# A change to a kernel

A Trainium2 kernel in raw Bass. Each change is traced through the code before it is run; then its result is given, and at the end why.

## The inputs

From the reference program:

~~~python
D_MODEL = 1024
BATCH = 1
SEQ = 512
DEPTH = 1
D_MIX = D_MODEL
N_MIXERS = 4
GROUP_W = D_MIX // N_MIXERS
HEAD_DIM = 64
N_HEADS_G = GROUP_W // HEAD_DIM
SSD_STATE = 128
SSD_CONV = 4
SSD_CHUNK = 128
RWKV_DECAY_LORA = 32
RWKV_A_LORA = 32
RWKV_GATE_LORA = 64
RWKV_GN_EPS = 64e-5
GLA_DK = GROUP_W // 2
GLA_HEAD_K = GLA_DK // N_HEADS_G
GLA_GATE_LORA = 16
GLA_GATE_TAU = 16.0
GLA_CHUNK = 64
MLSTM_CONV = 4
MLSTM_CHUNK = 64
N_EXPERTS = 32
TOP_K = 4
D_EXPERT = D_MODEL
SWIGLU_LIMIT = 7.0
SWIGLU_ALPHA = 1.702
EXPERT_BLOCK = 128
PLE_DIM = 256
DEEPNORM_ALPHA = (2 * DEPTH) ** 0.25
DEEPNORM_BETA = (8 * DEPTH) ** -0.25
LN_EPS = 1e-5
NORM_EPS = 1e-5
SSD_SPLITS = (GROUP_W, GROUP_W, SSD_STATE, SSD_STATE, N_HEADS_G)
RWKV_SPLITS = (GROUP_W, GROUP_W, GROUP_W, RWKV_DECAY_LORA, RWKV_A_LORA, RWKV_GATE_LORA)
GLA_SPLITS = (GLA_DK, GLA_DK, GROUP_W, GLA_GATE_LORA, GROUP_W)
MLSTM_SPLITS = (GROUP_W, GROUP_W, GROUP_W, N_HEADS_G, N_HEADS_G, GROUP_W)
DEPTH_2 = 2
def setup_inputs(seed=0):
    out = dict(first_inputs(seed))
    for name, value in second_inputs(seed + 1).items():
        if name != "x":
            out[name + "_2"] = value
    return out
def setup_inputs(seed=0):
    import zlib
    import numpy as np
    out = dict(_drawn_inputs(seed))
    spreads = {}
    factors = {'mlstm_i_b': 8.0,
     'da_lambda_2': 3.295,
     'da_norm_g_2': 21.443,
     'hg_lb_fwd_2': 8.0,
     'hg_lb_bwd_2': 8.0,
     'hg_norm_g_2': 29.585,
     'conv_b_2': 6.618,
     'mem_2': 3.163,
     'w_mem_kv_2': 3.192}
    for name, (base, spread) in spreads.items():
        noise = np.random.default_rng([zlib.crc32(name.encode()), seed]).standard_normal(out[name].shape)
        drawn = base * np.exp(spread * noise) if base else spread * noise
        out[name] = __import__('jax').numpy.asarray(drawn.astype(out[name].dtype))
    for name, factor in factors.items():
        out[name] = (out[name] * factor).astype(out[name].dtype)
    return out
~~~

## The kernel

This version passes the check below. Parts that the changes do not touch are left out, as marked.

~~~python
from contextlib import ExitStack, contextmanager
import numpy as np
import concourse.bass as bass
from concourse import mybir
F32 = mybir.dt.float32
I32 = mybir.dt.int32
F32R = mybir.dt.float32r
ALU = mybir.AluOpType
ACT = mybir.ActivationFunctionType
AX = mybir.AxisListType
P = 128
S = 512
NT = S // P
D = 1024
DT = D // P
# ... lines 16 to 18 left out
FT = FF // P
# ... lines 20 to 46 left out
def constants():
# ... lines 48 to 59 left out
    quad = (s // 4 == t // 4) & (s <= t)
# ... lines 61 to 136 left out
def stage(nc, *names):
    with ExitStack() as ctx:
        sems = [ctx.enter_context(nc.semaphore(n)) for n in names]
# ... lines 140 to 144 left out
def lasting(nc, *names):
    with ExitStack() as ctx:
        sems = [ctx.enter_context(nc.semaphore(n)) for n in names]
# ... lines 148 to 160 left out
    def all(self):
        self.eng.wait_ge(self.sem, self.n)
# ... lines 163 to 169 stand in the diff
    def ps(self, ctx, name, shape):
        self.made += 1
        return ctx.enter_context(self.nc.psum_tensor(f"{name}_{self.made}", shape, F32))
    def c(self, name, rows=P, part=None, width=P, base=0):
        held, (o, n) = (self.const, CONST[name]) if name in CONST else (self.first, FIRST[name])
        if part is not None:
            o, n = o + part * width, width
        return held[base:rows, o:o + n]
# ... lines 178 to 180 left out
def load(K, pairs):
    nc = K.nc
    with stage(nc, "loaded") as (block, loaded):
        @block.sync
        def _(sp):
            for dst, src in pairs:
                sp.dma_start(dst, src).then_inc(loaded, 16)
            sp.wait_ge(loaded, 16 * len(pairs))
SLOT = [2 * (h % 2) + h // 2 for h in range(H)]
def split(K, x, high, low):
    nc = K.nc
    with stage(nc, "high_ready", "low_ready") as (block, high_ready, low_ready):
        @block.scalar
        def _(act):
            for k in range(x.shape[1]):
                nc.scalar.activation(high[:, k, :], x[:, k, :], ACT.Copy).then_inc(high_ready, 1)
        @block.vector
        def _(dve):
            for k in range(x.shape[1]):
                dve.wait_ge(high_ready, k + 1)
                nc.vector.tensor_tensor(low[:, k, :], x[:, k, :], high[:, k, :], ALU.subtract).then_inc(low_ready, 1)
def project(K, w, n_tiles, kt, high, low, n, out, residual=None, alpha=1.0, ring=4):
# ... lines 203 to 205 left out
    with ExitStack() as ctx:
        raw = K.sb(ctx, "w_raw", [P, ring, kt * P])
        wh = K.sb(ctx, "w_high", [P, ring, kt * P], F32R)
        wl = K.sb(ctx, "w_low", [P, ring, kt * P], F32R)
        acc = K.ps(ctx, "acc", [P, ring, 512])
        with stage(nc, *[f"loaded{r}" for r in range(ring)], "high_ready", "low_ready", "product", "taken") as (block, *sems):
            loaded, (high_ready, low_ready, product, taken) = sems[:ring], sems[ring:]
            @block.sync
            def _(sp):
                for r in range(ring):
                    sp.dma_start(raw[:, r, :], w[r]).then_inc(loaded[r], 16)
                if rounds > 1:
                    with sp.Fori(1, rounds) as i:
                        for r in range(ring):
                            sp.wait_ge(low_ready, (i - 1) * ring + (r + 1))
                            sp.dma_start(raw[:, r, :], w[bass.ds(i * ring + r, 1), :, :].rearrange("a p k -> (a p) k")).then_inc(loaded[r], 16)
            @block.scalar
            def _(act):
                def round_of(i, first):
                    for r in range(ring):
# ... lines 226 to 228 left out
                        nc.scalar.activation(wh[:, r, :], raw[:, r, :], ACT.Copy).then_inc(high_ready, 1)
# ... lines 230 to 234 left out
            def _(dve):
# ... lines 236 to 244 left out
                def round_of(i, first):
                    for r in range(ring):
                        dve.wait_ge(high_ready, i * ring + (r + 1))
                        nc.vector.tensor_tensor(wl[:, r, :], raw[:, r, :], wh[:, r, :], ALU.subtract).then_inc(low_ready, 1)
# ... lines 249 to 258 left out
            def _(pe):
                def round_of(i, first):
                    for r in range(ring):
                        pe.wait_ge(high_ready, i * ring + (r + 1))
# ... lines 263 to 268 left out
                        pe.wait_ge(low_ready, i * ring + (r + 1))
# ... lines 270 to 278 left out
def parts_of(K, x, n=S):
    with ExitStack() as ctx:
        high = K.sb(ctx, "x_high", [P, x.shape[1], n], F32R)
        low = K.sb(ctx, "x_low", [P, x.shape[1], n], F32R)
        split(K, x, high, low)
        yield high, low
NORM_SEMS = ["x_mean", "x_centred", "x_squared", "x_var", "x_root", "x_inverse", "x_spread", "x_scaled", "x_biased",
             "x_high", "x_low"]
EARLY_SEMS = ["e_summed", "e_shift", "e_prepared", "e_centred", "e_squared"]
class Early:
    def __init__(self, K, x, m, mu, var, sq, sems):
        self.K, self.x, self.m, self.mu, self.var, self.sq = K, x, m, mu, var, sq
        self.summed, self.shift, self.prepared, self.centred, self.squared = sems
# ... lines 292 to 300 left out
        self.K.nc.tensor.matmul(self.mu, weight, total, start=True, stop=True).then_inc(self.shift, 1)
    def pe_start(self, pe):
        self.K.nc.tensor.matmul(self.var[:, 0:P], self.K.c("ones"), self.K.c("zeros"), start=True, stop=False)
    def pe_square(self, pe, j):
        pe.wait_ge(self.squared, j + 1)
        quarter_sums(self.K, self.var, self.sq(j))
    def pe_offset(self, pe, j):
        pe.wait_ge(self.centred, j + 1)
# ... lines 309 to 312 left out
    def dve_centre(self, dve, j):
        self.K.nc.vector.tensor_tensor(self.x[:, j, :], self.x[:, j, :], self.mu, ALU.subtract).then_inc(self.centred, 1)
# ... lines 315 to 326 stand in the diff
        mm = K.nc.tensor.matmul(out[32 * c:32 * c + 32, 0:P], weight, sq[:, c * P:(c + 1) * P], start=False, stop=stop)
    return mm
class Norm:
    def __init__(self, K, x, gain, bias, mu, spare, sq, root, sems, high=None, low=None):
        self.K, self.x, self.gain, self.bias, self.mu, self.spare, self.sq = K, x, gain, bias, mu, spare, sq
        self.root, self.high, self.low = root, high, low
        (self.mean_ready, self.centred, self.squared, self.var_ready, self.root_ready, self.inverse, self.spread,
         self.scaled, self.biased, self.high_ready, self.low_ready) = sems
# ... lines 335 to 349 left out
    def pe(self, pe):
        nc, K = self.K.nc, self.K
        nc.tensor.matmul(self.spare[:, 0:P], K.c("ones"), K.c("zeros"), start=True, stop=False)
        for j in range(DT):
            pe.wait_ge(self.squared, j + 1)
# ... lines 355 to 359 left out
    def pe_early(self, pe, last, offset):
        quarter_sums(self.K, self.spare, last)
        pe.wait_ge(self.mean_ready, 1)
        quarter_sums(self.K, self.spare, offset, self.K.c("minus128", P, 0, 1).to_broadcast([P, 32]), True).then_inc(self.var_ready, 1)
        self.pe_spread(pe)
    def pe_spread(self, pe):
        nc, K = self.K.nc, self.K
# ... lines 367 to 371 left out
    def act_squares(self, act):
        nc = self.K.nc
        for j in range(DT):
            act.wait_ge(self.centred, j + 1)
            nc.scalar.activation(self.sq(j), self.x[:, j, :], ACT.Square).then_inc(self.squared, 1)
        self.act_root(act)
    def act_root(self, act):
        nc = self.K.nc
        act.wait_ge(self.var_ready, 1)
        nc.scalar.activation(self.root, self.spare[:, 0:P], ACT.Sqrt, bias=self.K.c("eps", P, 0, 1)).then_inc(self.root_ready, 1)
    def act_results(self, act):
        nc = self.K.nc
        for j in range(DT):
# ... lines 385 to 387 left out
            else:
                nc.scalar.activation(self.high[:, j, :], self.x[:, j, :], ACT.Identity, bias=self.bias(j)).then_inc(self.high_ready, 1)
    def act_bias(self, act, j):
        act.wait_ge(self.low_ready, j + 1)
        self.K.nc.scalar.activation(self.x[:, j, :], self.x[:, j, :], ACT.Identity, bias=self.bias(j)).then_inc(self.biased, 1)
    def dve(self, dve, mean_made):
        nc, K, x = self.K.nc, self.K, self.x
        if not mean_made:
            dve.wait_ge(self.mean_ready, 1)
        for j in range(DT):
            nc.vector.tensor_tensor(x[:, j, :], x[:, j, :], self.mu, ALU.subtract).then_inc(self.centred, 1)
        dve.wait_ge(self.centred, DT)
# ... lines 400 to 402 left out
    def act_early(self, act, offset):
        self.K.nc.scalar.activation(offset, self.mu, ACT.Square).then_inc(self.mean_ready, 1)
        self.act_root(act)
    def dve_early(self, dve):
        nc, x = self.K.nc, self.x
        def centre(j):
            nc.vector.tensor_tensor(x[:, j, :], x[:, j, :], self.mu, ALU.subtract).then_inc(self.centred, 1)
# ... lines 410 to 434 left out
def last_norm(K, x, gain, bias, out):
    nc = K.nc
    with ExitStack() as ctx:
        sq = K.sb(ctx, "sq", [P, DT, S])
# ... lines 439 to 489 left out
        self.nc, self.a, self.mem, self.raw, self.wh, self.wl, self.out = K.nc, a, mem, raw, wh, wl, out
        self.high, self.low, self.count = K.mem_parts[:, 0, :, :], K.mem_parts[:, 1, :, :], 2 * MEM_TILES
    def signals(self, sems):
        self.mem_in, self.split_h, self.split_l = sems[0:3]
        self.loaded, (self.w_high, self.w_low, self.product, self.taken), self.stored = sems[3:5], sems[5:9], sems[9:11]
# ... lines 495 to 546 left out
def recurrences(K, U, gate_up, g, bonus, y, memory):
    nc = K.nc
    L = [slice(c * P, (c + 1) * P) for c in range(NT)]
# ... lines 550 to 555 left out
    with ExitStack() as ctx:
# ... lines 557 to 582 left out
        sq = K.sb(ctx, "sq", [P, 2, S])
# ... lines 584 to 1134 left out
def opening(K, a, x, y, U, lora, gate_up, g, bonus):
    nc = K.nc
    L = [slice(c * P, (c + 1) * P) for c in range(NT)]
# ... lines 1138 to 1142 left out
    with ExitStack() as c1:
        high = K.sb(c1, "x_high", [P, DT, S], F32R)
        low = K.sb(c1, "x_low", [P, DT, S], F32R)
        raw = K.sb(c1, "w_raw", [P, 2, D])
        wh = K.sb(c1, "w_high", [P, 2, D], F32R)
        wl = K.sb(c1, "w_low", [P, 2, D], F32R)
# ... lines 1149 to 1170 left out
        py, pz, pzt = ([G[:, 2 * f + i, :].rearrange("p (h t) -> p h t", t=P) for i in range(2)] for f in range(3))
# ... lines 1172 to 1178 left out
        def dst_of(n):
            src, dst, t = items[n]
# ... lines 1181 to 1188 left out
        with stage(nc, *names) as (block, *sems):
# ... lines 1190 to 1389 left out
            def _(act):
# ... lines 1391 to 1394 left out
                def high_part(n):
                    act.wait_ge(loaded[n % 2], 16 * (n // 2) + 16)
                    if n >= 2:
                        act.wait_ge(product, n - 1)
                    nc.scalar.activation(wh[:, n % 2, :], raw[:, n % 2, :], ACT.Copy).then_inc(high_ready, 1)
# ... lines 1400 to 1662 left out
def arrival(K, a, x, y, gates, kept, gain, bias):
    nc = K.nc
    with ExitStack() as ctx:
        high = K.sb(ctx, "y_high", [P, DT, S], F32R)
        low = K.sb(ctx, "y_low", [P, DT, S], F32R)
        raw = K.sb(ctx, "w_raw", [P, 3, D])
        wh = K.sb(ctx, "w_high", [P, 2, D], F32R)
        wl = K.sb(ctx, "w_low", [P, 2, D], F32R)
        xt = y[:, :, :].rearrange("p j s -> p (j s)").rearrange("p (j d) -> p j d", d=D)
        sq = K.sb(ctx, "sq", [P, DT, S])
# ... lines 1673 to 1693 left out
        spare = K.ps(ctx, "spare", [P, S])
# ... lines 1695 to 1699 left out
        with stage(nc, *names, *NORM_SEMS) as (block, *sems):
# ... lines 1701 to 1791 left out
            def _(act):
                def high_part(n):
                    act.wait_ge(loaded[n % 3], 16 * (n // 3) + 16)
                    if n >= 2:
                        act.wait_ge(product, n - 1)
                    nc.scalar.activation(wh[:, n % 2, :], raw[:, n % 3, :], ACT.Copy).then_inc(w_split_h, 1)
# ... lines 1798 to 1868 left out
CW = 2048
SLOTS = P
AHEAD = 2
RAW = 6
PARTS = 4
TRASH = S
ROWS = S + SLOTS
def mixture(K, a, x, gates, kept, gain, shift):
# ... lines 1877 to 1879 left out
    with ExitStack() as ctx:
# ... lines 1881 to 1883 left out
        spare = K.sb(ctx, "spare", [P, 1])
# ... lines 1885 to 1891 left out
        before = K.sb(ctx, "before", [P, NT - 1, EXPERTS])
# ... lines 1893 to 1895 left out
        with ExitStack() as held:
# ... lines 1897 to 1903 left out
            sg = K.sb(held, "sg", [P, 512])
# ... lines 1905 to 1907 left out
            wh = K.sb(held, "wh", [P, PARTS, CW], F32R)
            wl = K.sb(held, "wl", [P, PARTS, CW], F32R)
            raw = K.sb(held, "raw", [P, RAW, CW])
# ... lines 1911 to 1920 left out
        late = sg[:, 0:P].rearrange("p (j e) -> p j e", j=NT)
        with stage(nc, *[f"loaded{r}" for r in range(RAW)], "mask_ready", "placed", "few_ready", "number_ready", "g_high", "copied", "gates_turned",
# ... lines 1923 to 2096 left out
            def _(act):
                def high_part(e, m, first):
                    act.wait_ge(loaded[m % RAW], e * (CHUNKS // RAW * 16) + (16 * (m // RAW) + 16))
                    if not (first and m < PARTS):
                        act.wait_ge(used, e * CHUNKS + (m - PARTS + 1))
                    nc.scalar.activation(wh[:, m % PARTS, :], raw[:, m % RAW, :], ACT.Copy).then_inc(w_high, 1)
# ... lines 2103 to 2272 left out
        self.nc, self.over, self.over_ready, self.x_in, self.w, self.bias, self.late, self.out, self.pd = K.nc, over, over_ready, x_in, w, bias, late, out, pd
        self.pg, self.pv = pu[:, 0:2, :], pu[:, 2:4, :]
        (self.ones_ready, self.x_loaded, self.loaded, self.up, self.clipped, self.sigmoid, self.value, self.glu, self.down, self.added) = sems
# ... lines 2276 to 2284 left out
            self.sg = K.sb(held, "sg", [P, 2, S])
# ... lines 2286 to 2371 left out
class Embedding:
    def __init__(self, K, ctx, sems, a, x, gain, bias, acc, bank, mu, spare):
        self.K, self.nc, self.a, self.x, self.acc, self.bank = K, K.nc, a, x, acc, bank
# ... lines 2375 to 2391 left out
        self.y_in, self.loaded = sems[:NT], sems[NT:NT + 3]
# ... lines 2393 to 2407 left out
    def tensor(self, pe):
        K, nc, x, norm, acc, bank = self.K, self.nc, self.x, self.norm, self.acc, self.bank
        p_high, p_low, v_high, v_low, wh, wl, high, low = self.p_high, self.p_low, self.v_high, self.v_low, self.wh, self.wl, self.high, self.low
# ... lines 2411 to 2466 left out
    def scalar(self, act):
        nc, acc, norm = self.nc, self.acc, self.norm
        def high_part(n):
            act.wait_ge(self.loaded[n % 3], 16 * (n // 3) + 16)
            if n >= 2:
                act.wait_ge(self.product, n - 1)
            nc.scalar.activation(self.wh[:, n % 2, :], self.raw[:, n % 3, :], ACT.Copy).then_inc(self.w_split_h, 1)
# ... lines 2474 to 2496 left out
    def vector(self, dve):
        nc, x, high, low, g = self.nc, self.x, self.high, self.low, self.g
        def low_part(n):
            dve.wait_ge(self.w_split_h, n + 1)
            nc.vector.tensor_tensor(self.wl[:, n % 2, :], self.raw[:, n % 3, :], self.wh[:, n % 2, :], ALU.subtract).then_inc(self.w_split_l, 1)
        low_part(0)
        low_part(1)
        for k in range(DT):
            dve.wait_ge(self.turned, k + 1)
            nc.vector.tensor_tensor(x[:, k, :], x[:, k, :], self.bank[k % 3], ALU.add).then_inc(self.added, 1)
            if k:
                dve.wait_ge(self.x_split_h, k)
                nc.vector.tensor_tensor(low[:, k - 1, :], x[:, k - 1, :], high[:, k - 1, :], ALU.subtract).then_inc(self.x_split_l, 1)
        dve.wait_ge(self.x_split_h, DT)
        nc.vector.tensor_tensor(low[:, DT - 1, :], x[:, DT - 1, :], high[:, DT - 1, :], ALU.subtract).then_inc(self.x_split_l, 1)
# ... lines 2512 to 2523 left out
def first_block(K, a, x, outer):
    nc = K.nc
    with ExitStack() as ctx:
        gates = K.sb(ctx, "gates", [P, NT, EXPERTS])
        c1 = ctx.enter_context(ExitStack())
# ... lines 2529 to 2554 left out
FIRST_TILES = 3
# ... lines 2556 to 2559 left out
TILE_AT = [16, 17, 18, 19, 12, 13, 14, 15, 24, 25, 26, 27, 20, 21, 22, 23] + list(range(12)) + [32, 33, 34, 28, 29, 30, 31, 35]
NTILE = 36
T_FF, T_Q, T_I, T_FB, T_DQ, T_DK, T_DV, T_MX, T_G = 0, 4, 8, 12, 16, 20, 24, 28, 31
OUT_UNITS = [(t, f) for f in (0, 1) for t in range(4)] + [(t, f) for t in range(4, 8) for f in (0, 1)]
def mixers(K, a, layer, x, cs, sn, gain, bias):
# ... lines 2565 to 2567 left out
    with ExitStack() as ctx:
        with ExitStack() as c0:
            high = K.sb(c0, "x_high", [P, DT, S], F32R)
            low = K.sb(c0, "x_low", [P, DT, S], F32R)
            raw = K.sb(c0, "w_raw", [P, 3, D])
            wh = K.sb(c0, "w_high", [P, FIRST_TILES, D], F32R)
            wl = K.sb(c0, "w_low", [P, 2, D], F32R)
        with ExitStack() as c1:
# ... lines 2576 to 2578 left out
            turned_t = K.sb(c1, "rope_t", [P, S])
            mem_p = K.sb(c1, "mem_p", [P, S])
            quad = {}
            late = {}
            for name in QUADS:
# ... lines 2584 to 2589 stand in the diff
            ends = K.sb(c1, "ends", [P, H, NT])
            lb = K.sb(c1, "lb", [P, 3, 2, H])
            eps = K.sb(c1, "eps", [P, 2])
            neglam = K.sb(c1, "neglam", [P, 2])
# ... lines 2594 to 2599 left out
            L = K.ps(c1, "lev", [P, 4, 512])
# ... lines 2601 to 2605 left out
            dq, dk, dv = quad["dq"], quad["dk"], quad["dv"]
            dvt, hgate, mx, dout = quad["hff"], quad["hfb"], quad["hq"], quad["sums"]
            prob, mem_kv, mout = quad["z0"], quad["vt"], quad["z1"]
            hsq, hsd, dsq = quad["z1"], quad["z2"][:, 0, :], quad["z2"][:, 0:2, :]
# ... lines 2610 to 2615 stand in the diff
            mvt = attt[:, 1024:2048].rearrange("p (t c) -> p t c", t=2)
            kv_k = mem_kv[:, 0:2, :].rearrange("p a (h m) -> p (a h) m", m=MEM)
            kv_v = mem_kv[:, 2:4, :].rearrange("p a (h m) -> p (a h) m", m=MEM)
# ... lines 2619 to 2628 left out
            def y_high_tile(t):
                return yh[:, t, :] if t < DT else dparts[:, 0, t - DT, :]
            def y_low_tile(t):
# ... lines 2632 to 2637 stand in the diff
                return list(range(NT - 1, -1, -1)) if d else list(range(NT))
            def half_of(i):
                return 4 << (i - 1)
# ... lines 2641 to 2656 left out
            with stage(nc, *names) as (block, *sems):
# ... lines 2658 to 2666 left out
                early = Early(K, x, 6, K.mu[:, :], K.spare[:, :], lambda j: kk[j // 4][:, j % 4, :], sems[-len(NORM_SEMS) - len(EARLY_SEMS):-len(NORM_SEMS)])
                norm = Norm(K, x, gain, bias, X0[:, :], X1[:, :], lambda j: xsq[j // 4][:, j % 4, :], turned_t[:, 0:P],
                            norm_sems, high, low)
                x_low = norm.low_ready
                loaded = [loaded0, loaded1, loaded2]
# ... lines 2672 to 2678 stand in the diff
                            t, f = OUT_UNITS[n - NTILE]
                            src = a["w_out_2"][layer][t][:, f * 6 * P:(f + 1) * 6 * P]
                        else:
                            src = a["w_in_2"][layer][TILE_AT[n]]
                        sp.dma_start(raw[:, n % 3, 0:unit_width(n)], src).then_inc(loaded[n % 3], 16)
                        if n == 1 and layer == 0:
                            sp.dma_start(pos[:, :], a["positions_2"].to_broadcast([P, S])).then_inc(positions_in, 16)
# ... lines 2686 to 2693 stand in the diff
                @block.tensor
                def _(pe):
                    def room_for(n):
                        if n >= 31:
                            pe.wait_ge(taken, n)
                        elif n >= 2:
                            pe.wait_ge(taken, n - 1)
                    def tile(n, half=None):
# ... lines 2702 to 2708 stand in the diff
                            nc.tensor.matmul(o, wh[:, n % 3, c], high[:, k, :], start=(k == 0), stop=False)
                            nc.tensor.matmul(o, wh[:, n % 3, c], low[:, k, :], start=False, stop=False)
                        if not half:
                            pe.wait_ge(low_ready, n + 1)
# ... lines 2713 to 2717 left out
                    def first_tiles():
                        for k in range(DT):
# ... lines 2720 to 2731 stand in the diff
                                c = slice(k * P, (k + 1) * P)
                                mm = nc.tensor.matmul(bank_of(n), wl[:, n % 2, c], high[:, k, :], start=False, stop=(k == DT - 1))
# ... lines 2734 to 2804 left out
                    def rot(i):
                        pe.wait_ge(taken, T_DQ + i + 1)
                        pe.wait_ge(rot_used, i) if i else pe.wait_ge(lam_exp, 1)
                        src = dq if i < 4 else dk
                        nc.tensor.matmul(X1[:, :], K.c("rot"), src[:, i % 4, :], start=True, stop=True).then_inc(rot_done, 1)
# ... lines 2810 to 2860 left out
                    def sums(n):
# ... lines 2862 to 2879 left out
                    def d_means(heads):
                        pe.wait_ge(d_squared, heads[-1] + 1)
                        if heads[0] == 0:
                            pe.wait_ge(taken, NTILE)
# ... lines 2884 to 2894 left out
                        token_spread(d_bank(h), dsd[:, h, :]).then_inc(d_spread, 1)
                    def out_unit(i, between=None):
# ... lines 2897 to 2903 stand in the diff
                            if t >= 4:
                                pe.wait_ge(w_taken, t - 3)
                            elif t in (0, 2):
# ... lines 2907 to 2917 left out
                        pe.wait_ge(low_ready, n + 1)
# ... lines 2919 to 2922 left out
                    def mem_scores(n):
                        h, j = steps[n]
                        if j == 0:
                            pe.wait_ge(taken, (30, 30, 31, NTILE)[h])
# ... lines 2927 to 3033 left out
                    for i in range(4, len(OUT_UNITS)):
                        if i == len(OUT_UNITS) - 3:
                            early.pe_shift(pe, dv[:, 0, :])
                        out_unit(i, squares if i == len(OUT_UNITS) - 1 else None)
                    early.pe_offset(pe, 7)
# ... lines 3039 to 3049 stand in the diff
                        nc.scalar.activation(destination[n], bank_of(n), func).then_inc(taken, 1)
                    def after(n):
                        take(n)
                        high_part(n + 3)
# ... lines 3054 to 3107 left out
                    def d_square(h):
# ... lines 3109 to 3111 left out
                        nc.scalar.activation(dsq[:, h % 2, :], dout[:, h, :], ACT.Square).then_inc(d_squared, 1)
                    def d_sqrt(i):
                        act.wait_ge(d_mean, i + 1)
                        src = (acc[:, 0, 0:2 * P], acc[:, 0, 0:P], X1[:, 0:P])[i]
                        dst = dsd[:, (0, 2, 3)[i]:(2, 3, 4)[i], :]
                        nc.scalar.activation(dst, src.rearrange("p (h t) -> p h t", t=P), ACT.Sqrt, scale=1.0 / share ** 2, bias=eps[:, 1:2]).then_inc(d_root, 1)
# ... lines 3118 to 3135 left out
                    def y_high(src, t):
                        nc.scalar.activation(y_high_tile(t), src, ACT.Copy).then_inc(yh_ready, 1)
                    if layer:
# ... lines 3139 to 3145 stand in the diff
                    nc.scalar.activation(lb[:, 0, :, :], lb[:, 0, :, :], ACT.Sigmoid).then_inc(lb_ready, 1)
                    for n in range(0, 4):
# ... lines 3148 to 3208 left out
                    nc.scalar.activation(hsq[:, :, :], hout[:, :, :], ACT.Square).then_inc(h_squared, 1)
# ... lines 3210 to 3214 left out
                    nc.scalar.activation(hsd, L[:, 0, :], ACT.Sqrt, bias=eps[:, 0:1]).then_inc(h_root, 1)
# ... lines 3216 to 3267 left out
                    high_part(NTILE + 4)
                    act.wait_ge(d_normed, H)
# ... lines 3270 to 3285 stand in the diff
                        step(nc.vector.tensor_scalar(angle, angle, K.c("freq", P, 0, 1), None, ALU.mult))
                    def rope_turns():
# ... lines 3288 to 3356 left out
                    def keep(d, i):
# ... lines 3358 to 3363 left out
                        for j in (0, 1):
                            dve.wait_ge(matched, 14 * d + 4 + 2 * (i - 1) + j + 1)
                            dst = query_side(att[:, 2 * j:2 * j + 2, :].rearrange("p c (h t) -> p (c h) t", t=P), i, d)
                            src = L[:, 2 * (i % 2) + j, :].rearrange("p (g n m) -> p g n m", g=2 * H, m=half_of(i))
                            nc.vector.copy_predicated(dst, m, src).then_inc(kept, 1)
# ... lines 3369 to 3613 left out
                    for i in range(5, len(OUT_UNITS)):
# ... lines 3615 to 3621 left out
                        elif OUT_UNITS[i - 1][1]:
                            out_take(OUT_UNITS[i - 1][0])
                            early.add(dve, dv[:, 0, :], OUT_UNITS[i - 1][0], w_taken)
                    for t in range(2, 6):
                        early.dve_centre(dve, t)
                    for t in (6, 7):
# ... lines 3628 to 3633 stand in the diff
    wcol, bcol = COLS["conv_w_2"][0] + 3 * 2 * FT * layer, COLS["conv_b_2"][0] + 2 * FT * layer
    PART = FT // 2
    UP = 2 * FT
    UNITS = UP + 2 * DT
    with ExitStack() as ctx:
        with ExitStack() as c0:
            sq = K.sb(c0, "sq", [P, DT, S])
        high = K.sb(ctx, "x_high", [P, DT, S], F32R)
        low = K.sb(ctx, "x_low", [P, DT, S], F32R)
        hh = K.sb(ctx, "h_high", [P, FT, S], F32R)
        hl = K.sb(ctx, "h_low", [P, FT, S], F32R)
# ... lines 3645 to 3652 stand in the diff
        with stage(nc, "loaded0", "loaded1", "loaded2", "high_ready", "low_ready", "product", "centre", "sides", "silu", "full", "done",
                   "done_low", "taken", *EARLY_SEMS, *NORM_SEMS) as (block, *sems):
            loaded = sems[:3]
# ... lines 3656 to 3672 stand in the diff
                        src = w_down[t][:, f * PART * P:(f + 1) * PART * P]
                    sp.dma_start(raw[:, u % 3, 0:width(u)], src).then_inc(loaded[u % 3], 16)
            @block.tensor
            def _(pe):
                def up_low(u):
                    o = ps[:, u // 2 % 2, u % 2, :]
                    pe.wait_ge(low_ready, u + 1)
                    for k in range(DT):
                        c = slice(k * P, (k + 1) * P)
                        mm = nc.tensor.matmul(o, wl[:, u % 2, c], high[:, k, :], start=False, stop=(k == DT - 1))
                    mm.then_inc(product, 1)
                def first_up():
                    for k in range(DT):
# ... lines 3686 to 3693 stand in the diff
                            nc.tensor.matmul(ps[:, u // 2 % 2, u % 2, :], wh(u)[:, c], low[:, k, :], start=False, stop=False)
                    for u in range(FIRST_TILES):
                        up_low(u)
                def up(n, g):
# ... lines 3698 to 3704 stand in the diff
                        nc.tensor.matmul(o, wh(u)[:, c], low[:, k, :], start=False, stop=False)
                    up_low(u)
                def down(t, f, between=None):
                    u, o = UP + 2 * t + f, acc[:, t % 2, :]
                    if t >= 2 and f == 0:
# ... lines 3710 to 3716 stand in the diff
                        nc.tensor.matmul(o, wh(u)[:, c], hl[:, f * PART + k, :], start=False, stop=False)
                    if between is not None:
                        between()
                    pe.wait_ge(low_ready, u + 1)
# ... lines 3721 to 3736 left out
                    down(t, 1, squares if t == DT - 1 else None)
                early.pe_offset(pe, DT - 1)
# ... lines 3739 to 3758 stand in the diff
                        high_part(2 * n + 3)
                    middle(n, 0)
                    high_part(2 * n + 4 if n < FT - 1 else UP + 1)
# ... lines 3762 to 3765 left out
                    nc.scalar.activation(sg[:, :], cv[:, 0, :], ACT.Silu).then_inc(silu, 1)
                    act.wait_ge(full, n + 1)
# ... lines 3768 to 3781 stand in the diff
                    nc.vector.scalar_tensor_tensor(cv[:, g, 1:S], ps[:, n % 2, g, 0:S - 1], K.cols[:, o:o + 1], cv[:, g, 1:S],
                                                   ALU.mult, ALU.add).then_inc(sides, 1)
# ... lines 3784 to 3788 left out
                def take(t):
                    dve.wait_ge(product, UP + 2 * t + 2)
# ... lines 3791 to 3795 left out
                for n in range(FT):
# ... lines 3797 to 3804 left out
                    nc.vector.tensor_tensor(sg[:, :], cv[:, 1, :], sg[:, :], ALU.mult).then_inc(full, 1)
                    dve.wait_ge(full, n + 1)
                    dve.wait_ge(done, n + 1)
                    nc.vector.tensor_tensor(hl[:, n, :], sg[:, :], hh[:, n, :], ALU.subtract).then_inc(done_low, 1)
                    dve.wait_ge(done_low, n + 1)
                for t in range(DT):
                    if t:
# ... lines 3812 to 3814 left out
                        early.add(dve, total[:, :], t - 1, taken)
                early.dve_prepare(dve, DT - 1, ALPHA2)
                for t in range(DT - 1):
                    early.dve_centre(dve, t)
# ... lines 3819 to 3824 stand in the diff
        sn = K.sb(ctx, "sn", [P, S])
        K.spare = K.ps(ctx, "x_var", [P, S])
        for layer in range(2):
# ... lines 3828 to 3853 left out
        "w_in_2": np.stack([tiles_of(w) for w in i["w_in_2"]]),
# ... lines 3855 to 3874 left out
        K = Kit(nc, const, cols)
        K.mem_parts = mem_parts
# ... lines 3877 to 3889 left out
~~~

## The check

Each version is built for the chip and then run in the instruction-level simulator with its race detector on. The run must end, and the outputs must be finite and agree with the reference within bounds. A version can fail by a data race, a semaphore race, a deadlock, NaN or inf, wrong values, a read of memory that it has not written, or a refusal by the build. The simulator fills memory that was never written with NaN and refuses most reads of bytes that still belong to an earlier tile.

## Change 1, to the kernel above

~~~diff
--- before.py
+++ after.py
@@ -163,7 +163,7 @@
 class Kit:
     def __init__(self, nc, const, cols):
         self.nc, self.const, self.cols, self.first, self.mu, self.made = nc, const, cols, None, None, 0
-        self.spare, self.last_square = None, None
+        self.spare, self.last_square, self.ahead = None, None, None
     def sb(self, ctx, name, shape, dtype=F32):
         self.made += 1
         return ctx.enter_context(self.nc.sbuf_tensor(f"{name}_{self.made}", shape, dtype))
@@ -315,12 +315,11 @@
     def dve_take(self, dve, j, made):
         dve.wait_ge(self.prepared, j - self.m + 1)
         self.K.nc.vector.tensor_tensor(self.x[:, j, :], self.x[:, j, :], made, ALU.add).then_inc(self.centred, 1)
-    def act_squares(self, act):
-        nc = self.K.nc
-        nc.scalar.activation(self.sq(DT - 1)[:, 0:1], self.K.c("eps", P, 0, 1), ACT.Sqrt)
-        for j in range(DT):
-            act.wait_ge(self.centred, j + 1)
-            nc.scalar.activation(self.sq(j), self.x[:, j, :], ACT.Square).then_inc(self.squared, 1)
+    def act_warm(self, act):
+        self.K.nc.scalar.activation(self.sq(DT - 1)[:, 0:1], self.K.c("eps", P, 0, 1), ACT.Sqrt)
+    def act_square(self, act, j):
+        act.wait_ge(self.centred, j + 1)
+        self.K.nc.scalar.activation(self.sq(j), self.x[:, j, :], ACT.Square).then_inc(self.squared, 1)
 def quarter_sums(K, out, sq, weight=None, stop=False):
     weight = K.c("mean1024", P, 0, 32) if weight is None else weight
     for c in range(NT):
@@ -2584,6 +2583,10 @@
                 with ExitStack() as c2:
                     if name == "dq":
                         late["da_parts"] = K.sb(c2, "da_parts", [P, 2, H, S], F32R)
+                    if name == "sums":
+                        late["ahead_0"] = K.sb(c2, "ahead", [P, 2, D], F32R)
+                    if name == "z0":
+                        late["ahead_1"] = K.sb(c2, "ahead", [P, 2, D], F32R)
                     if name == "dv":
                         late["positions"] = K.sb(c2, "positions", [P, S], I32)
                 quad[name] = K.sb(c1, name, [P, H, S])
@@ -2610,6 +2613,11 @@
             dsd = quad["z2"][:, 2, :].rearrange("p (h t) -> p h t", t=P)
             xsq = [quad["z0"], quad["z1"]]
             dparts = late["da_parts"]
+            ahead, given = K.ahead, 0 if K.ahead is None else FIRST_TILES
+            queries = quad["hq"][:, :, :].rearrange("p h s -> p (h s)")
+            totals = quad["sums"][:, :, :].rearrange("p h s -> p (h s)")
+            next_raw = [queries[:, 0:D], queries[:, D:2 * D], totals[:, 0:D]]
+            next_high = [late["ahead_0"][:, 1, :], late["ahead_1"][:, 0, :], late["ahead_1"][:, 1, :]]
             pos, angle, turns = late["positions"], dk[:, 0, :], dk[:, 1, :]
             attt = att[:, :, :].rearrange("p h s -> p (h s)")
             pT = attt[:, 0:1024].rearrange("p (a t q) -> p a t q", a=2, q=P)
@@ -2632,6 +2640,10 @@
                 return yl[:, t, :] if t < DT else dparts[:, 1, t - DT, :]
             def unit_width(n):
                 return D if n < NTILE else 6 * P
+            def raw_of(n):
+                return ahead[n][0] if n < given else raw[:, n % 3, 0:unit_width(n)]
+            def high_of(n):
+                return ahead[n][1] if n < given else wh[:, n % 3, 0:unit_width(n)]
             def bank_of(n):
                 return L[:, 3, :] if n == 2 else acc[:, n % 2 if n < 30 else 0, :]
             def order(d):
@@ -2672,7 +2684,11 @@
                 steps = [(h, j) for h in range(H) for j in range(NT)]
                 @block.sync
                 def _(sp):
-                    for n in range(NTILE + len(OUT_UNITS)):
+                    if given:
+                        sp.dma_start(raw[:, 0, :], a["w_in_2"][layer][TILE_AT[3]]).then_inc(loaded[0], 16)
+                        sp.dma_start(raw[:, 1, :], a["w_in_2"][layer][TILE_AT[4]]).then_inc(loaded[1], 16)
+                        sp.dma_start(raw[:, 2, :], a["w_in_2"][layer][TILE_AT[5]]).then_inc(loaded[2], 16)
+                    for n in range(2 * given, NTILE + len(OUT_UNITS)):
                         if n >= 3:
                             sp.wait_ge(low_ready, n - 2)
                         if n >= NTILE:
@@ -2686,8 +2702,14 @@
                         if n == T_MX + 3:
                             sp.wait_ge(chunk_done, 8)
                             sp.dma_start(mem_kv[:, :, :].rearrange("p h (a m) -> p (h a) m", m=MEM), a["mem_kv"][layer]).then_inc(mem_in, 16)
+                    for u in range(FIRST_TILES):
+                        n = NTILE + len(OUT_UNITS) + u
+                        sp.wait_ge(low_ready, n - 2)
+                        sp.dma_start(next_raw[u], a["w_up_2"][layer][u // 2][:, u % 2 * D:(u % 2 + 1) * D]).then_inc(loaded[n % 3], 16)
                 @block.gpsimd
                 def _(pool):
+                    if given:
+                        pool.wait_ge(low_ready, given)
                     nc.gpsimd.memset(att[:, :, :], 0.0).then_inc(cleared, 1)
                     pool.wait_ge(chunk_done, 4)
                     nc.gpsimd.memset(att[:, :, :], 0.0).then_inc(cleared, 1)
@@ -2702,7 +2724,7 @@
                         o = bank_of(n)
                         ks = range(DT) if half is None else range(4 * half, 4 * half + 4)
                         if not half:
-                            pe.wait_ge(high_ready, n + 1)
+                            pe.wait_ge(high_ready, n + 1 - given)
                             room_for(n)
                         for k in ks:
                             c = slice(k * P, (k + 1) * P)
@@ -2720,12 +2742,12 @@
                             c = slice(k * P, (k + 1) * P)
                             pe.wait_ge(norm.high_ready, k + 1)
                             for n in range(FIRST_TILES):
-                                if k == 0:
+                                if k == 0 and n >= given:
                                     pe.wait_ge(high_ready, n + 1)
-                                nc.tensor.matmul(bank_of(n), wh[:, n, c], high[:, k, :], start=(k == 0), stop=False)
+                                nc.tensor.matmul(bank_of(n), high_of(n)[:, c], high[:, k, :], start=(k == 0), stop=False)
                             pe.wait_ge(x_low, k + 1)
                             for n in range(FIRST_TILES):
-                                nc.tensor.matmul(bank_of(n), wh[:, n, c], low[:, k, :], start=False, stop=False)
+                                nc.tensor.matmul(bank_of(n), high_of(n)[:, c], low[:, k, :], start=False, stop=False)
                         for n in range(FIRST_TILES):
                             pe.wait_ge(low_ready, n + 1)
                             for k in range(DT):
@@ -2897,7 +2919,7 @@
                         n = NTILE + i
                         t, f = OUT_UNITS[i]
                         o = L[:, t % 4, :]
-                        pe.wait_ge(high_ready, n + 1)
+                        pe.wait_ge(high_ready, n + 1 - given)
                         if f == 0:
                             pe.wait_ge(yh_ready, 6)
                             pe.wait_ge(yl_ready, 6)
@@ -3039,11 +3061,14 @@
                 @block.scalar
                 def _(act):
                     def high_part(n):
-                        act.wait_ge(loaded[n % 3], 16 * (n // 3) + 16)
+                        act.wait_ge(loaded[n % 3], 16 * ((n - given) // 3) + 16)
                         if n >= 3:
                             act.wait_ge(product, n - 2)
-                        r = slice(0, unit_width(n))
-                        nc.scalar.activation(wh[:, n % 3, r], raw[:, n % 3, r], ACT.Copy).then_inc(high_ready, 1)
+                        nc.scalar.activation(high_of(n), raw_of(n), ACT.Copy).then_inc(high_ready, 1)
+                    def next_part(u):
+                        n = NTILE + len(OUT_UNITS) + u
+                        act.wait_ge(loaded[n % 3], 16 * ((n - given) // 3) + 16)
+                        nc.scalar.activation(next_high[u], next_raw[u], ACT.Copy)
                     def take(n):
                         act.wait_ge(product, n + 1)
                         func = ACT.Sigmoid if n < T_Q else ACT.Copy
@@ -3139,7 +3164,7 @@
                         norm.act_early(act, xsq[0][:, 0, :])
                     else:
                         norm.act_squares(act)
-                    for n in range(FIRST_TILES):
+                    for n in range(given, FIRST_TILES):
                         high_part(n)
                     norm.act_results(act)
                     act.wait_ge(lb_diff, 2)
@@ -3270,16 +3295,25 @@
                     y_high(dout[:, 3, :], 11)
                     for i in range(5, len(OUT_UNITS)):
                         high_part(NTILE + i)
-                    early.act_squares(act)
+                    early.act_warm(act)
+                    for j in (0, 1):
+                        early.act_square(act, j)
+                    next_part(0)
+                    next_part(1)
+                    for j in range(2, 6):
+                        early.act_square(act, j)
+                    next_part(2)
+                    for j in (6, 7):
+                        early.act_square(act, j)
                 @block.vector
                 def _(dve):
                     step = Own(dve, own)
                     def low_part(n):
-                        dve.wait_ge(high_ready, n + 1)
+                        if n >= given:
+                            dve.wait_ge(high_ready, n + 1 - given)
                         if n >= 2:
                             dve.wait_ge(product, n - 1)
-                        r = slice(0, unit_width(n))
-                        nc.vector.tensor_tensor(wl[:, n % 2, r], raw[:, n % 3, r], wh[:, n % 3, r], ALU.subtract).then_inc(low_ready, 1)
+                        nc.vector.tensor_tensor(wl[:, n % 2, 0:unit_width(n)], raw_of(n), high_of(n), ALU.subtract).then_inc(low_ready, 1)
                     def rope_angle():
                         dve.wait_ge(positions_in, 16)
                         step(nc.vector.tensor_copy(angle, pos[:, :]))
@@ -3628,6 +3662,7 @@
                         dve.wait_ge(product, NTILE + OUT_UNITS.index((t, 1)) + 1)
                         early.dve_take(dve, t, L[:, t % 4, :])
             K.last_square = kk[1][:, 3, :]
+            K.ahead = list(zip(next_raw, next_high))
 def feed_forward(K, a, layer, x, gain, bias):
     nc = K.nc
     w_up, w_down = a["w_up_2"][layer], a["w_down_2"][layer]
@@ -3645,8 +3680,10 @@
         raw = K.sb(ctx, "w_raw", [P, 3, PART * P])
         whs = K.sb(ctx, "w_high", [P, 2 * D + PART * P], F32R)
         wl = K.sb(ctx, "w_low", [P, 2, PART * P], F32R)
+        with ExitStack() as c1:
+            next_cv = K.sb(c1, "ahead", [P, 2, D], F32R)
         cv = K.sb(ctx, "cv", [P, 2, S])
-        sg = K.sb(ctx, "sg", [P, S])
+        sg = K.sb(ctx, "sg", [P, 2 * S])[:, 0:S]
         total = K.sb(ctx, "x_sum", [P, S])
         ps = K.ps(ctx, "ps", [P, 2, 2, S])
         acc = K.ps(ctx, "acc", [P, 2, S])
@@ -3656,17 +3693,26 @@
             high_ready, low_ready, product, centre, sides, silu, full, done, done_low, taken = sems[3:13]
             norm = Norm(K, x, gain, bias, K.mu[:, :], K.spare[:, :], None, cv[:, 0, 0:P], sems[13 + len(EARLY_SEMS):], high, low)
             early = Early(K, x, 7, K.mu[:, :], K.spare[:, :], lambda j: sq[:, j, :], sems[13:13 + len(EARLY_SEMS)])
+            ahead = K.ahead
+            next_high = [next_cv[:, 0, :], next_cv[:, 1, :], whs[:, PART * P:PART * P + D]]
+            following = FIRST_TILES if layer == 0 else 0
             def width(u):
-                return DT * P if u < UP else PART * P
+                return DT * P if u < UP or u >= UNITS else PART * P
+            def raw_of(u):
+                return ahead[u][0] if u < FIRST_TILES else raw[:, u % 3, 0:width(u)]
             def wh(u):
+                if u < FIRST_TILES:
+                    return ahead[u][1]
                 at = u % 3 * D if u < UP else (2 * D, 0)[u % 2]
                 return whs[:, at:at + width(u)]
             @block.sync
             def _(sp):
-                for u in range(UNITS):
-                    if u >= 3:
+                for u in range(FIRST_TILES, UNITS + following):
+                    if u >= 6:
                         sp.wait_ge(low_ready, u - 2)
-                    if u < UP:
+                    if u >= UNITS:
+                        src = a["w_in_2"][layer + 1][TILE_AT[u - UNITS]]
+                    elif u < UP:
                         src = w_up[u // 2][:, u % 2 * DT * P:(u % 2 + 1) * DT * P]
                     else:
                         t, f = (u - UP) // 2, u % 2
@@ -3686,8 +3732,6 @@
                         c = slice(k * P, (k + 1) * P)
                         pe.wait_ge(norm.high_ready, k + 1)
                         for u in range(FIRST_TILES):
-                            if k == 0:
-                                pe.wait_ge(high_ready, u + 1)
                             nc.tensor.matmul(ps[:, u // 2 % 2, u % 2, :], wh(u)[:, c], high[:, k, :], start=(k == 0), stop=False)
                         pe.wait_ge(norm.low_ready, k + 1)
                         for u in range(FIRST_TILES):
@@ -3698,7 +3742,7 @@
                     u, o = 2 * n + g, ps[:, n % 2, g, :]
                     if n >= 2 and g == 0:
                         pe.wait_ge(sides, 4 * (n - 1))
-                    pe.wait_ge(high_ready, u + 1)
+                    pe.wait_ge(high_ready, u + 1 - FIRST_TILES)
                     for k in range(DT):
                         c = slice(k * P, (k + 1) * P)
                         nc.tensor.matmul(o, wh(u)[:, c], high[:, k, :], start=(k == 0), stop=False)
@@ -3710,7 +3754,7 @@
                         pe.wait_ge(taken, t - 1)
                     if t == 0:
                         pe.wait_ge(done_low, (f + 1) * PART)
-                    pe.wait_ge(high_ready, u + 1)
+                    pe.wait_ge(high_ready, u + 1 - FIRST_TILES)
                     for k in range(PART):
                         c = slice(k * P, (k + 1) * P)
                         nc.tensor.matmul(o, wh(u)[:, c], hh[:, f * PART + k, :], start=(f == 0 and k == 0), stop=False)
@@ -3739,20 +3783,24 @@
             @block.scalar
             def _(act):
                 def high_part(u):
-                    act.wait_ge(loaded[u % 3], 16 * (u // 3) + 16)
+                    act.wait_ge(loaded[u % 3], 16 * (u // 3))
                     if u > UP:
                         act.wait_ge(product, u - 1)
-                    elif u >= 3:
+                    else:
                         act.wait_ge(product, u - 2)
-                    nc.scalar.activation(wh(u), raw[:, u % 3, 0:width(u)], ACT.Copy).then_inc(high_ready, 1)
+                    nc.scalar.activation(wh(u), raw_of(u), ACT.Copy).then_inc(high_ready, 1)
+                def next_part(i):
+                    u = UNITS + i
+                    act.wait_ge(loaded[u % 3], 16 * (u // 3))
+                    if i == 2:
+                        act.wait_ge(product, UNITS - 1)
+                    nc.scalar.activation(next_high[i], raw[:, u % 3, 0:D], ACT.Copy)
                 def middle(n, g):
                     act.wait_ge(product, 2 * n + g + 1)
                     o = n + FT * g
                     nc.scalar.activation(cv[:, g, :], ps[:, n % 2, g, :], ACT.Identity, bias=K.cols[:, bcol + o:bcol + o + 1],
                                          scale=K.cols[:, wcol + 2 * FT + o:wcol + 2 * FT + o + 1]).then_inc(centre, 1)
                 norm.act_early(act, sg[:, :])
-                for u in range(FIRST_TILES):
-                    high_part(u)
                 norm.act_results(act)
                 for n in range(FT):
                     if n < FT - 1:
@@ -3768,14 +3816,22 @@
                     nc.scalar.activation(hh[:, n, :], sg[:, :], ACT.Copy).then_inc(done, 1)
                 for u in range(UP + 2, UNITS):
                     high_part(u)
-                early.act_squares(act)
+                early.act_warm(act)
+                for i in range(following - 1):
+                    next_part(i)
+                for j in range(DT - 1):
+                    early.act_square(act, j)
+                if following:
+                    next_part(2)
+                early.act_square(act, DT - 1)
             @block.vector
             def _(dve):
                 def low_part(u):
-                    dve.wait_ge(high_ready, u + 1)
+                    if u >= FIRST_TILES:
+                        dve.wait_ge(high_ready, u + 1 - FIRST_TILES)
                     if u >= 2:
                         dve.wait_ge(product, u - 1)
-                    nc.vector.tensor_tensor(wl[:, u % 2, 0:width(u)], raw[:, u % 3, 0:width(u)], wh(u), ALU.subtract).then_inc(low_ready, 1)
+                    nc.vector.tensor_tensor(wl[:, u % 2, 0:width(u)], raw_of(u), wh(u), ALU.subtract).then_inc(low_ready, 1)
                 def left(n, g):
                     dve.wait_ge(centre, 2 * n + g + 1)
                     o = wcol + n + FT * g
@@ -3819,6 +3875,7 @@
                 dve.wait_ge(product, UNITS)
                 early.dve_take(dve, DT - 1, acc[:, (DT - 1) % 2, :])
         K.last_square = sq[:, DT - 1, :]
+        K.ahead = [(raw[:, i, 0:D], next_high[i]) for i in range(FIRST_TILES)]
 def second_block(K, a, x, out):
     with ExitStack() as ctx:
         cs = K.sb(ctx, "cs", [P, S])
~~~

### Trace

1. The diff in order:
- `Kit` gains `ahead`.
- `Early.act_squares` becomes `act_warm` plus `act_square(j)`.
- `mixers` overlays `ahead_0` on `sums` and `ahead_1` on `z0`, 8 KiB each, and makes `next_raw` and `next_high` views of `hq`, `sums` and `z0`. `raw_of` and `high_of` pick the first three tiles.
- Sync preloads tiles 3 to 5, loops from `2 * given`, then loads three `w_up` units. The pool waits on `low_ready`.
- PE, ACT and DVE counts of `high_ready` and `loaded` shift by `given`. ACT gains `next_part`.
- `feed_forward` always takes units 0 to 2 from `K.ahead`, overlays `next_cv` on `cv` and a widened `sg`, loads three following tiles when `layer == 0`, and hands on `raw`, `next_cv` and `whs`.

2. Is any caller left on the removed `Early.act_squares`? Both printed `early.act_squares` calls are replaced. `norm.act_squares(act)` belongs to `Norm`, whose method stands. Closed.

3. Mixers, layer 0: `K.ahead` is None, so `given` = 0. `range(0, 52)` and every wait equal the earlier ones. `raw_of` and `high_of` slice as before.

4. Mixers, layer 1: `given` = 3. Preloads of tiles 3, 4, 5 put 16 on `loaded[0..2]`, and `high_part(3)` waits for 16*0+16. Tile 6 goes to slot 0 after `low_ready` 4, meaning `low_part(3)` finished, and `high_part(6)` waits for 32, the second DMA on that slot. Tile 51: (51-3)//3 = 16 gives 272, and n = 3, 6, ..., 51 are 17 DMAs, 272. `high_part(3)` makes `high_ready` 1, and PE waits 3+1-3 = 1. `low_ready` still counts all tiles, because `low_part(0..2)` increment it. The skipped `n == 1` block is conditional on layer 0 anyway.

5. Next loads in mixers: n = 52, 53, 54. Layer 0: `loaded[1]` has 17 DMAs (1..49), the new one makes 288, and 16*(52//3)+16 = 288. Slot 0 at n = 54: 19 DMAs, 304, and 16*18+16 = 304. Layer 1: n = 52 gives 16*(49//3)+16 = 272, with DMAs 4..49 being 16 and the new one 17. Agreed.

6. Does the DMA land on live `hq` or `sums`? `mx` and `dout` are those quads. The first waits for `low_ready` 50, hence `low_part(49)`, which waited for product 48. Product 48 lies beyond output unit i = 4, the first with f = 1, which multiplies y tiles 6 to 11. Those parts come from reading `dout[:, 3, :]` among others, and `mx` feeds the memory attention behind such tiles. `prob` in `z0` is likewise upstream of them. The early squares go to `kk` and the running sum to `dv`. The definition of `kk` is left out. On the printed names these are not `hq`, `sums` or `z0`.

7. Does ACT stall in a cycle? `next_part(1)` needs `low_ready` 51, so `low_part(50)`, product 49. `next_part(2)` needs `low_ready` 52, so `low_part(51)`, product 50, which is unit i = 13. PE takes squares only inside i = 15. DVE has its output low parts in the loop before `early.dve_centre(dve, t)` for t = 2..5. No edge leads back to a later square, so this does not deadlock.

8. Feed forward counts: units start at 3. Slot 0 receives u = 3, and `high_part(3)` waits 16*(3//3) = 16. For u = 6 the wait is 32, second DMA, and the sync wait is `low_ready` 4, so `low_part(3)` has read slot 0. ACT issues 3, 4, 5, ..., so `high_ready` for u is u-2 = u+1-3. The last, UNITS-1, follows the same arithmetic.

9. `K.ahead` pairs `raw[:, i, 0:D]` with tile i, while the DMA uses `raw[:, u % 3]` with u = UNITS+i. Is UNITS a multiple of three? FF is left out. The passing code puts unit UP at `2 * D` after product UP-2, while units UP-2 and UP-1 may be live in slots (UP-2)%3 and (UP-1)%3. Neither may be slot 2, so UP%3 = 2. UNITS = UP+16 is then divisible by three. The pairing is right.

10. `next_high[2]` covers PART*P to PART*P+D of `whs`. Unit UNITS-1 is odd and sits at 0 to PART*P, disjoint. Unit UNITS-2 sits at 2*D and may overlap; `act.wait_ge(product, UNITS - 1)` covers its PE reads, and its DVE read came before its product. `next_cv` is 8192 bytes: `cv` 4096 plus widened `sg` 4096. Their final readers feed `done_low`, and the preceding `high_part` waits for down products that required all of it. `root` and the mean offset there are finished early.

11. ACT order at the FF end: squares 0 to 6, then `next_part(2)` on product UNITS-1 and `low_ready` UNITS, then square 7. PE finishes (7, 0) before the squares inside `down(7, 1)`. Square 7 depends on the last take, after product UNITS, so it cannot be awaited inside that unit. In layer 1 `range(-1)` is empty. No cycle.

12. `next_part` has no increment. The Trainium skill's PSUM page says ScalarE queues are strict FIFO, and a later `act_square` on that queue carries `squared`. The next readers are in the next stage, as with `last_square`.

13. Can new tenants overwrite the handed tiles early in layer 1? The pool clears `att` after `low_ready` 3. `low_part(2)` waits for product 1, and `first_tiles` issues all 24 high and 24 low-activation products before tile 0's product, so PE and DVE reads of `ahead` are both over. This closes for `att`. `act_early` writes `xsq[0][:, 0, :]` in `z0` at once, and take(0) may run beside `low_part(2)`. Whether these addresses meet `raw`, `whs` or `next_cv` depends on `QUADS`, FF and the left-out allocations. Likewise FF's immediate `raw` DMAs against `hq`, `sums` and `z0`. No printed line shows an overlap.

14. Operands: the `next_high` tiles are F32R written by ACT, as `wh` was. `next_raw` is F32, 1024 wide, matching the `w_up` slices. `sg` grows 2 KiB; the space total cannot be formed from the printed lines.

15. Weighing: all counters, the slot phase and the release of overlaid memory agree. The riskiest new access is the handed tiles read under new tenants; `pool.wait_ge(low_ready, given)` closes it for `att`, and the remaining address question is unprinted. A pass is forecast, with a data race as the main alternative.

Verdict before the run: it passes the check (chance of passing: 71 in 100).

### Result

The version passed the check.

## Why change 1 passed

A near version failed with a semaphore race:

~~~text
SemaphoreRace: SP (I-8250) increments semaphore 101:loaded1 from 272 to 288 and is not ordered after Activation (I-11267)'s wait for it >= 272, which can be met by SP (I-8245) (incremented it to 272) and also by this update: on hardware the wait may pass after either.
~~~

From that version to this one:

~~~diff
--- before.py
+++ after.py
@@ -2705,4 +2705,5 @@
                     for u in range(FIRST_TILES):
                         n = NTILE + len(OUT_UNITS) + u
+                        sp.wait_ge(low_ready, n - 2)
                         sp.dma_start(next_raw[u], a["w_up_2"][layer][u // 2][:, u % 2 * D:(u % 2 + 1) * D]).then_inc(loaded[n % 3], 16)
                 @block.gpsimd
@@ -3298,7 +3299,10 @@
                     for j in (0, 1):
                         early.act_square(act, j)
-                    for u in range(FIRST_TILES):
-                        next_part(u)
-                    for j in range(2, DT):
+                    next_part(0)
+                    next_part(1)
+                    for j in range(2, 6):
+                        early.act_square(act, j)
+                    next_part(2)
+                    for j in (6, 7):
                         early.act_square(act, j)
                 @block.vector
~~~

The easiest place to break is the tail that adds loads 52, 53 and 54 to the three `loaded` semaphores. Load 52 goes to `loaded[1]`. In layer 0 that semaphore has 17 earlier loads (1 to 49), so it goes from 272 to 288, while `high_part(49)` waits for 16*16+16 = 272.

The near version lacked `sp.wait_ge(low_ready, n - 2)` in this loop. Its last wait on SP was for load 51, `low_ready` 49. That covers `low_part(48)` and says nothing about ACT's wait for tile 49. The message names exactly 272 to 288 on `loaded1`. The rule comes from the message: an increment must be ordered after an earlier wait that it could also meet, or after the increments that this wait counted. That this is the layer 0 mixers stage is likely, since layer 1 ends `loaded[1]` at 272.

With the line, load 52 needs `low_ready` 50. `low_part(49)` needs `high_ready` 50, which `high_part(49)` increments after its wait has passed. Loads 53 and 54 are tied the same way to tiles 50 and 51. The same line also delays the overwriting of `hq` and `sums`; the near version ran without it, and its message names only the semaphore, so whether that data would race too is not shown. The moved `next_part(2)` adds no cycle: it needs product 50, and PE takes squares only inside the last unit.

On a chip. No chip run of this version is shown, and a pass in the simulator leaves that open.

The trace in hindsight. The forecast was right. The counts in steps 4, 5 and 8 and the cycle test in step 7 carried it. But step 5 only matched 288 with 288; it never asked whether load 52 can arrive while ACT still waits for 272. Step 6 followed the deciding wait, `low_ready` 50, for the data in `hq` and `sums` alone, so the semaphore order was left untested. Steps 6 and 13 rested on left-out lines for `kk`, `QUADS` and the addresses under the handed tiles; the pass settles those doubts for the simulator. Step 9 derived the slot phase from the passing code without FF.

To carry over. When loads are appended to a ring of DMA semaphores, check for each new increment that a chain of waits orders it after the previous consumer's wait on that same semaphore, or after the increments which that wait counted, besides checking that the final counts match.
